# A change to a kernel

A Trainium2 kernel in Tile. Each change is traced through the code before it is run; then its result is given, and at the end why.

## The inputs

From the reference program:

~~~python
D_MODEL = 2048
BATCH = 1
SEQ = 128
DEPTH = 2
DEC_BATCH = 1
DEC_SEQ = 256
PAST_LEN = 128
GRID_W = 64
CONV_WIDTH = 31
CONV_CH = D_MODEL // 2
N_HEADS_B = 8
HEAD_DK = 128
HEAD_DV = 128
KEY_DIM = N_HEADS_B * HEAD_DK
VAL_DIM = N_HEADS_B * HEAD_DV
SHORT_CONV = 3
CHUNK = 64
EPS = 1e-6
IN_SPLITS = (CONV_CH, CONV_CH, CONV_CH, KEY_DIM, KEY_DIM, VAL_DIM, VAL_DIM,
             2 * N_HEADS_B, 2 * N_HEADS_B, D_MODEL, D_MODEL)
IN_WIDTH = 3 * CONV_CH + 2 * KEY_DIM + 2 * VAL_DIM + 4 * N_HEADS_B + 2 * D_MODEL
kernel_name = "hybrid_conformer_gdn_diffusion_step"
_first_inputs = setup_inputs
_narrow_inputs = setup_inputs
~~~

The reference program's inputs, by name, type and shape:

~~~text
x_prompt: float32 [1, 128, 2048]
x_sample: float32 [1, 256, 2048]
state_delta: float32 [1, 2, 2, 8, 128, 128]
c: float32 [1, 2048]
c_ctx: float32 [2048]
w_mod: float32 [2, 2048, 6144]
b_mod: float32 [2, 6144]
norm_g: float32 [2, 2048]
w_in: float32 [2, 2048, 11296]
conv_a_w: float32 [2, 31, 1024]
conv_a_b: float32 [2, 1024]
ln_a_g: float32 [2, 1024]
ln_a_b: float32 [2, 1024]
w_pa: float32 [2, 1024, 2048]
conv_qkv_w: float32 [2, 3, 3072]
a_log: float32 [2, 2, 8]
dt_bias: float32 [2, 2, 8]
head_norm_g: float32 [2, 128]
w_pb: float32 [2, 1024, 2048]
w_o: float32 [2, 2048, 2048]
final_norm_g: float32 [2048]
~~~

## The kernel

This version passes the check below. Parts that the changes do not touch are left out, as marked.

~~~python
from contextlib import ExitStack
import concourse.bass as bass
import concourse.tile as tile
from concourse import mybir
from concourse._compat import with_exitstack
F32 = mybir.dt.float32
F32R = mybir.dt.float32r
I32 = mybir.dt.int32
AF = mybir.ActivationFunctionType
ALU = mybir.AluOpType
P = 128
D = 2048
KT = D // P
NTOK = 384
NB = 3
CTX = slice(0, 128)
LAT = slice(128, 384)
DEPTH = 2
H = 8
NI = 6
CW = 31
GW = 64
EPS = 1e-6
NEG = -1.0e30
POOL = 4
OPEN = 18
WT = 5
NA = 3
DX = 7
DY = 5
DZ = 12
TP = 33
PD = 4
CX = 4
HNA = 2
MG = 0.3
WL = 1.5
SAME = 0.125
CROSS = 0.2
SLACK = 0.2
RAW_J = (6, 12)
EARLY_J = (1, 2, 4, 6, 8, 10, 11, 12, 14)
START = ("", "eFEE", "FEEE", "FEEE", "FEEE", "FEE", "FEE", "FEE", "F")
FILL = 0.0
PAR = [("norm_g", 16), ("b_mod", 48), ("conv_w", 8 * CW), ("conv_b", 8), ("ln_g", 8),
       ("ln_b", 8), ("cqkv", 24 * 3), ("hn_g", 1), ("a_log", 16), ("dt_bias", 16)]
PAR_OFF = {}
_o = 0
for _n, _w in PAR:
    PAR_OFF[_n] = (_o, _o + _w)
    _o += _w
NPAR = _o
CST = [("ident", 128), ("mask_f", 128), ("mask_b", 128), ("xmask", 64), ("hmask", 32), ("lowneg", 1), ("hsel", 2),
       ("ones", 128), ("sel32", 32), ("sel2", 2)]
CST_OFF = {}
_o = 0
for _n, _w in CST:
    CST_OFF[_n] = (_o, _o + _w)
    _o += _w
NCST = _o
@with_exitstack
def hybrid_step_kernel(ctx: ExitStack, tc: tile.TileContext, x_in, cvec, w_mod, w_modt, w_first, w_in, w_ba,
                       w_p, w_o, params, fin_g, state, consts, tris, y_out, st_out):
    nc = tc.nc
    ctx.enter_context(tc.manual_schedule())
    clock = {"pe": 0.0, "dve": 0.0, "act": 0.0, "pool": 0.0, "sp": 0.0, "dma": 0.0}
    pull = [lambda t: False]
    port = {"dve": [], "pool": []}
    booked = {}
    last = [0.0]
    def size(ap):
        n = 1
        for v in ap.shape[1:]:
            n *= v
        return n
    def region(ap):
        dims = list(ap.ap)
        pst, pn = dims[0]
        off = ap.offset
        f = sum(abs(st) * (n - 1) for st, n in dims[1:]) + 1
        if pst == 0 or ap.tensor.name.startswith(("in_", "out_", "dd", "dx", "gdram", "gpart", "x_spill")):
            return 0, 128, 0, 1 << 30
        return off // pst, off // pst + pn, off % pst, off % pst + f
    def ready(e, outs, ins):
        t = 0.0
        for aps, wr in ((ins, False), (outs, True)):
            for ap in aps:
                a, b, c, d = region(ap)
                for r in booked.get(ap.tensor.name, ()):
                    if r[0] < b and a < r[1] and r[2] < d and c < r[3]:
                        for fin, eng in ((r[4], r[5]), (r[6], r[7]))[:2 if wr else 1]:
                            if eng == e:
# ... lines 93 to 97 left out
    def port_free(e, t):
        for a, b in port["pool" if e == "dve" else "dve"]:
            if a <= t < b:
                return b
        return t
    def on_port(e, ins):
        return e == "pool" or not any(x.tensor.name.startswith(("pm", "pg", "px")) for x in ins)
    def book(e, cost, outs, ins, latency=0.0):
        start = max(clock[e], ready(e, outs, ins))
        if e in port and on_port(e, ins):
            start = port_free(e, start)
            port[e] = port[e][-40:] + [(start, start + cost)]
# ... lines 110 to 127 left out
    def aps(*a):
        return [x for x in a if isinstance(x, bass.AP)]
    def act(out, in_, func, **k):
        rows_ = aps(k.get("scale"), k.get("bias"))
        c = (0.05 if in_.tensor.name.startswith("p") else 0.093) + 0.093 * len(rows_) + size(in_) * 0.834e-3
        book("act", c, [out] + aps(k.get("accum_out")), [in_] + rows_)
        return nc.scalar.activation(out, in_, func, **k)
    array = [(128, True, True)]
    def mm_(out, lhsT, rhs, start, stop):
        n = size(rhs)
        rows_, cols = lhsT.shape[0], size(lhsT)
        if rhs.dtype == F32R:
            c = (n + 32) / 2400.0
        elif rows_ == 128 and cols == 128:
            c = max(n, 120) / 600.0 + 0.01
        elif rows_ == 128:
            c = n / 2400.0 + 0.01
        else:
            c = 0.03 if rows_ == 32 else 0.05
        shape = (rows_, cols > 32, cols > 64)
        if shape != array[0]:
            c += 0.1
            array[0] = shape
        book("pe", c, [out], [lhsT, rhs])
        return nc.tensor.matmul(out, lhsT, rhs, start=start, stop=stop)
    def transpose(out, in_):
        book("pe", 0.11, [out], [in_])
        nc.tensor.transpose(out, in_, ident)
    filler = []
    filling = [False]
    def one_fill():
        while filler:
            filling[0] = True
            try:
                return next(filler[0]) != "wait"
            except StopIteration:
                filler.pop(0)
            finally:
                filling[0] = False
        return False
# ... lines 168 to 172 left out
            def start():
                t = max(ready(e, outs, ins), clock[e])
                return port_free(e, t) if on_port(e, ins) else t
# ... lines 176 to 182 left out
    stt = vec(nc.vector.scalar_tensor_tensor)
    tt = vec(nc.vector.tensor_tensor)
# ... lines 185 to 189 left out
    vsum = vec(nc.vector.tensor_reduce)
    ptt = vec(nc.gpsimd.tensor_tensor, 2.1e-3, "pool", 0.25)
    pset = vec(lambda out, value: nc.gpsimd.memset(out, value), 1e-3, "pool", 0.05)
    def dma(out, in_, q="sp", after=0.0):
        eng = {"sp": nc.sync, "act": nc.scalar, "pool": nc.gpsimd}[q]
        t = clock[q] = max(clock[q], ready(q, [out], [in_]), after)
        n = 1
        for v in out.shape:
            n *= v
        fin = t + n * 4 / 250e3
        if n >= 16384 and in_.tensor.name.startswith("in_"):
            fin = clock["dma"] = max(clock["dma"], t) + n * 4 / 365e3
        book(q, 1.0 if q == "pool" else 0.35, [out], [in_], fin - t + 2.0)
        eng.dma_start(out=out, in_=in_)
    cpool = ctx.enter_context(tc.tile_pool(name="cpool", bufs=1))
    lpool = ctx.enter_context(tc.tile_pool(name="lpool", bufs=1))
    wpool = ctx.enter_context(tc.tile_pool(name="wpool", bufs=3))
    big = ctx.enter_context(tc.tile_pool(name="big", bufs=36))
    tmp = ctx.enter_context(tc.tile_pool(name="tmp", bufs=7))
    hpool = ctx.enter_context(tc.tile_pool(name="hpool", bufs=8))
    sub = ctx.enter_context(tc.tile_pool(name="sub", bufs=1))
    sml = ctx.enter_context(tc.tile_pool(name="sml", bufs=2))
    dram = ctx.enter_context(tc.tile_pool(name="dram", bufs=1, space=bass.MemoryType.DRAM))
    ps_m = ctx.enter_context(tc.tile_pool(name="ps_m", bufs=3, space=bass.MemoryType.PSUM))
    ps_g = ctx.enter_context(tc.tile_pool(name="ps_g", bufs=4, space=bass.MemoryType.PSUM))
    ps_x = ctx.enter_context(tc.tile_pool(name="ps_x", bufs=1, space=bass.MemoryType.PSUM))
    def t2(shape, dt=F32):
        return big.tile(list(shape), dt, tag="t2", name="t2")
    def t1(shape=(P, NTOK), dt=F32):
        return tmp.tile(list(shape), dt, tag="t1", name="t1")
    def h1(shape):
        return hpool.tile(list(shape), F32, tag="h1", name="h1")
    def sm(n, shape, bufs=2):
        return sml.tile(list(shape), F32, tag=n, name=n, bufs=bufs)
    def pm():
        return ps_m.tile([P, NTOK], F32, tag="pm", name="pm")
    banks = []
    def bank_free(n):
        rs = booked.get(n, ())
        return max(max(r[4], r[6]) for r in rs) if any(r[7] for r in rs) else 1e9
    def pg(shape):
        t = ps_g.tile(list(shape), F32, tag="pg", name="pg")
        n = t.tensor.name
        if len(banks) < 4:
            banks.append(n)
        else:
            i = min(range(4), key=lambda j: bank_free(banks[j]))
            f = bank_free(banks[i])
            if f < 1e9:
                booked[n] = [[0, 128, 0, 1 << 30, f, "free", f, ""]]
            banks[i] = n
        return t
    def enough(need):
        return 4 - len(banks) + sum(bank_free(n) + CROSS <= clock["pe"] for n in banks) >= need
    def px(shape):
        return ps_x.tile(list(shape), F32, tag="px", name="px")
    def blk(ap):
        return ap.rearrange("p (b i) -> p b i", b=NB)
    cst = cpool.tile([P, NCST], F32, name="cst")
    par = [cpool.tile([P, NPAR], F32, name=f"par{l}") for l in range(DEPTH)]
    fing = cpool.tile([P, KT], F32, name="fing")
    cv = cpool.tile([P, KT, 2], F32, name="cv")
    def C(n):
        a, b = CST_OFF[n]
        return cst[:, a:b]
    def PR(l, n):
        a, b = PAR_OFF[n]
        return par[l][:, a:b]
# ... lines 258 to 261 left out
    x_spill = dram.tile([KT, P, NTOK], F32, name="x_spill")
    parts = {}
    gpart = dram.tile([DEPTH * 88, P, NTOK], F32, name="gpart")
    gdram = [dram.tile([48, P], F32, name=f"gdram{l}") for l in range(DEPTH)]
    csil = cpool.tile([P, KT, 32], F32, name="csil")
    cth = cpool.tile([P, KT, 2], F32, name="cth")
# ... lines 268 to 270 left out
    stt(out=csil[:, :, 0:2], in0=cth, scalar=1.0, in1=cv, op0=ALU.add, op1=ALU.mult)
    modt = [cpool.tile([P, 48, 2], F32, name=f"modt{l}") for l in range(DEPTH)]
    amul = [cpool.tile([P, KT, 2], F32, name=f"amul{l}") for l in range(DEPTH)]
    ghalf = [cpool.tile([P, KT, 2], F32, name=f"ghalf{l}") for l in range(DEPTH)]
    cqh = [PR(l, "cqkv").rearrange("p (a b) -> p a b", b=3) for l in range(DEPTH)]
    cwh = [PR(l, "conv_w").rearrange("p (a b) -> p a b", b=CW) for l in range(DEPTH)]
    def halve(l):
        for n in ("cqkv", "conv_w", "ln_g", "ln_b"):
            ts(out=PR(l, n), in0=PR(l, n), scalar1=0.5, scalar2=None, op0=ALU.mult)
# ... lines 280 to 282 left out
    def need_dma(n):
        while dma_at[0] < min(n, len(halves)):
            h = halves[dma_at[0]]
            h["w"] = wpool.tile([P, 8, P], F32, tag="w32", name="w32", bufs=NW32)
            i = dma_at[0]
            for a, b, src in h["src"] if isinstance(h["src"], list) else ((0, 8, h["src"]),):
                dma(out=h["w"][:, a:b, :], in_=src, after=halves[i - NW32]["freed"] if i >= NW32 else 0.0)
            dma_at[0] += 1
    def convert(h):
        h["hi"] = wpool.tile([P, 8, P], F32R, tag="whi", name="whi", bufs=LA + 1)
        h["lo"] = wpool.tile([P, 8, P], F32R, tag="wlo", name="wlo", bufs=LA + 1)
        act(h["hi"], h["w"], AF.Copy)
    def low_part(h):
        f = ptt if h["pool"] else tt
        f(out=h["lo"], in0=h["w"], in1=h["hi"].bitcast(F32), op=ALU.subtract)
        h["free"] = True
        h["freed"] = clock["pool" if h["pool"] else "dve"] + CROSS
    lowering = [False]
    def next_low():
        h = halves[low_at[0]]
        low_at[0] += 1
        lowering[0] = True
        low_part(h)
        lowering[0] = False
    def one_low(t):
        if low_at[0] >= conv_at[0] or lowering[0] or halves[low_at[0]]["pool"]:
            return False
        h = halves[low_at[0]]
        if port_free("dve", max(clock["dve"], ready("dve", [h["lo"]], [h["w"], h["hi"]]))) >= t - SLACK:
            return False
        next_low()
        return True
    pull[0] = one_low
    def low_parts():
        while low_at[0] < conv_at[0]:
            next_low()
    def weights(cur):
        while conv_at[0] < min(cur + LA + 1, len(halves)):
            i = conv_at[0]
            if i >= NW32 and not halves[i - NW32].get("free"):
                break
            need_dma(i + 1)
            if i > cur and ready("act", [], [halves[i]["w"]]) > max(clock["act"], clock["pe"]) + CX:
                break
            convert(halves[i])
# ... lines 328 to 330 left out
        n = dma_at[0]
        while n < len(halves) and n < conv_at[0] + NW32 and (n < NW32 or halves[n - NW32].get("free")):
            n += 1
        need_dma(n)
    def mm3(acc, h, i, pair, first, last):
        hi, lo = h["hi"][:, i, :], h["lo"][:, i, :]
        mm_(acc, hi, pair[:, 0, :], start=first, stop=False)
        mm_(acc, hi, pair[:, 1, :], start=False, stop=False)
        mm_(acc, lo, pair[:, 0, :], start=False, stop=last)
    def split(pair, src, hi_act=True, lo_eng=None):
        if hi_act:
            act(pair[:, 0, :], src, AF.Copy)
        else:
            vcopy(out=pair[:, 0, :], in_=src)
        (lo_eng or tt)(out=pair[:, 1, :], in0=src, in1=pair[:, 0, :].bitcast(F32), op=ALU.subtract)
    tasks = []
    def spawn(gen, wait=0):
        t = [gen, wait, "v", 1]
        tasks.append(t)
        return t
    def phase(ph):
        for t in list(tasks):
            if t[2] != ph:
                continue
            if ph == "p" and (clock["pe"] < t[1] or not enough(t[3])):
                continue
            if ph == "v" and t[1] > 0:
                t[1] -= 1
                if t[1] > 0:
                    continue
            last[0] = 0.0
            try:
                r = next(t[0])
            except StopIteration:
                tasks.remove(t)
                continue
            matrix = isinstance(r, str)
            t[2] = "p" if matrix else "v"
            t[1] = max(last[0], clock["dve"], clock["act"]) + MG if matrix else (r or 1)
            t[3] = int(r[1:] or 1) if matrix else 1
    def settle(done):
        while not done():
            while one_fill():
                pass
            phase("v")
            clock["pe"] += 1.0
            for e in ("dve", "act"):
                clock[e] = max(clock[e], clock["pe"])
            phase("p")
    def fill():
        while clock["dve"] < clock["pe"] + FILL and one_fill():
            pass
    pending = []
    evicting = [iter(())]
    def finish_eviction():
        for _ in evicting[0]:
            pass
    def flush():
        finish_eviction()
        while pending:
            for _ in pending.pop(0)() or ():
                pass
    def slot(cur, mms):
        phase("v")
        finish_eviction()
        while len(pending) > PD:
            for _ in pending.pop(0)() or ():
                pass
        g = evicting[0] = (pending.pop(0)() if pending else None) or iter(())
        next(g, None)
        low_parts()
        if cur is not None:
            weights(cur)
        load_mods()
        next(g, None)
        mms()
        fill()
        phase("p")
    def mod_job(l, cs):
        w = []
        def load(n):
            for a in ((0, 3, 6), (9, 12, 15))[n]:
                b = min(a + 3, KT)
                t = t2([P, 3, 2, P])
                dma(out=t[:, 0:b - a], in_=w_mod[cs[0]][:, a:b])
                w.append(t)
        def run():
            v = pg([P, 2, P])
            for q in range(2):
                def mms(q=q):
                    for k in range(8 * q, 8 * q + 8):
                        g = 32 * (k % 4)
                        mm_(v[g:g + 32], csil[:, k, :], w[k // 3][:, k % 3], start=(k < 4), stop=(k >= 12))
                slot(last_half[0], mms)
            live[0] -= 6
            spawn(finish(v))
        def finish(v):
            vs = t1([P, 2, P])
            act(vs, v, AF.Copy)
            yield "p"
            o = pg([P, 2, 2])
            for i in range(2):
                mm_(o[:, i, :], vs[:, i, :], C("sel2"), start=True, stop=True)
            yield
            for i, c in enumerate(cs):
                tt(out=modt[l][:, c, :], in0=o[:, i, :],
                   in1=PR(l, "b_mod")[:, c:c + 1].to_broadcast([P, 2]), op=ALU.add)
                if 16 <= c < 32:
                    k = c - 16
                    stt(out=amul[l][:, k, :], in0=modt[l][:, c, :], scalar=1.0,
                        in1=PR(l, "norm_g")[:, k:k + 1].to_broadcast([P, 2]), op0=ALU.add, op1=ALU.mult)
            while "v" not in rs_x:
                yield
            make_hn(l, k)
            live[0] += 1 - (k % 2)
            yield "p"
            ba_mm(k)
            hn_done.add(k)
        return {"w": w, "load": [lambda n=n: load(n) for n in range(2)], "run": run}
    live = [KT // 2 + 1]
    last_half = [-1]
    loads, n_loads = [], [0]
    def load_mods(n=0):
        while n_loads[0] < len(loads) and (
                n_loads[0] < n or live[0] + 3 <= TP and clock["dma"] < clock["pe"] + (DX if n_loads[0] < DZ else DY)):
            loads[n_loads[0]]()
            n_loads[0] += 1
            live[0] += 3
    hn_done = set()
    mod_done = set()
    def mod_rows(groups):
        items = [(l, c) for l, c0, n in groups for c in range(c0, c0 + n)]
        todo = [(kh, l, c) for kh in range(2) for l, c in items]
        tiles = {}
        def load(i):
            if i < len(todo):
                kh, l, c = todo[i]
                tiles[i] = sub.tile([P, 1024], F32, tag="ax", name="wm", bufs=NA)
                dma(out=tiles[i], in_=w_modt[16 * l + (c if l else c - 32), kh],
                    after=clock["dve"] + CROSS if i >= NA else 0.0)
        bc = {}
        def rows_of(kh):
            t = [[pg([P, 4, P]) for _ in range(2)] for _ in range(2)]
            for v in range(2):
                for q in range(2):
                    yield "p0"
                    for i in range(4):
                        k = 8 * kh + 4 * q + i
                        transpose(t[v][q][:, i, :], csil[:, k, v:v + 1].to_broadcast([P, P]))
                    yield
            bc[kh] = [[x.rearrange("p a b -> p (a b)") for x in y] for y in t]
# ... lines 482 to 484 left out
        part = lpool.tile([P, 48, 2, 4], F32, tag="part", name="part", bufs=1)
        junk = px([P, 512])
        for i, (kh, l, c) in enumerate(todo):
            if i % len(items) == 0:
                spawn(rows_of(kh))
                while kh not in bc:
                    yield "wait"
            w = tiles.pop(i)
            while ready("dve", [], [w]) + WL > clock["dve"]:
                yield "wait"
            for v in range(2):
                for q in range(2):
                    wq = w[:, 512 * q:512 * q + 512]
                    stt(out=wq if v else junk, in0=wq, scalar=1.0, in1=bc[kh][v][q],
                        op0=ALU.mult, op1=ALU.mult, accum_out=part[:, i % len(items), v, 2 * kh + q:2 * kh + q + 1])
                    yield
            load(i + NA)
            for gl, c0, n in groups:
                if kh == 1 and (l, c) == (gl, c0 + n - 1):
                    sl, i0 = slice(c0, c0 + n), items.index((l, c0))
                    m = modt[l][:, sl, :]
                    vsum(out=m, in_=part[:, i0:i0 + n], axis=mybir.AxisListType.X, op=ALU.add)
                    tt(out=m, in0=m, in1=PR(l, "b_mod")[:, sl].unsqueeze(2).to_broadcast([P, n, 2]), op=ALU.add)
                    if c0 <= 16 < c0 + n:
                        stt(out=amul[l], in0=modt[l][:, 16:32, :], scalar=1.0,
                            in1=PR(l, "norm_g").unsqueeze(2).to_broadcast([P, KT, 2]), op0=ALU.add, op1=ALU.mult)
                    if c0 + n == 48:
                        ts(out=ghalf[l], in0=modt[l][:, 32:48, :], scalar1=0.5, scalar2=None, op0=ALU.mult)
                    mod_done.add((l, c0))
    def sumsq(dst, src, first, eng):
        if first:
            act(dst, src, AF.Square)
        else:
            s = t1()
            act(s, src, AF.Square)
            eng(out=dst, in0=dst, in1=s, op=ALU.add)
    def rsqrt(x, tag, n=NB):
        y, t = sm(tag, [P, NB])[:, 0:n], sm(tag + "t", [P, NB])[:, 0:n]
        k = 0.375
        ts(out=y.bitcast(I32), in0=x.bitcast(I32), scalar1=-0.5, scalar2=1597463007.0, op0=ALU.mult, op1=ALU.add)
        tt(out=t, in0=x, in1=y, op=ALU.mult)
        stt(out=t, in0=t, scalar=-0.5 * k, in1=y, op0=ALU.mult, op1=ALU.mult)
        stt(out=y, in0=t, scalar=1.5 * k, in1=y, op0=ALU.add, op1=ALU.mult)
        tt(out=t, in0=x, in1=y, op=ALU.mult)
        stt(out=t, in0=t, scalar=1.0 / (k * k), in1=y, op0=ALU.mult, op1=ALU.mult)
        stt(out=t, in0=t, scalar=-10.0 / 3, in1=t, op0=ALU.add, op1=ALU.mult)
        stt(out=y, in0=t, scalar=5.0, in1=y, op0=ALU.add, op1=ALU.mult)
        return y
    def rows(acc, n, out, more=None):
        s = pg([P, NB])
        for b in range(NB):
            mm_(s[:, b:b + 1], blk(acc)[:, b, :], ones[:, 0:1], start=True, stop=more is None)
            if more is not None:
                mm_(s[:, b:b + 1], blk(more)[:, b, :], ones[:, 0:1], start=False, stop=True)
        yield
        m = sm("rm", [P, NB])
        ts(out=m, in0=s, scalar1=1.0 / n, scalar2=EPS, op0=ALU.mult, op1=ALU.add)
        r = rsqrt(m, "rr")
        yield "p"
        o = pg([P, NB, P])
        for b in range(NB):
            transpose(o[:, b, :], r[:, b:b + 1].to_broadcast([P, P]))
        yield
        out.append(t1())
        rs_x["ps"] = o.rearrange("p b i -> p (b i)")
        act(out[0], rs_x["ps"], AF.Copy)
    def now(gen):
        for _ in gen:
            pass
    hn = [None] * KT
    xt = [None] * KT
    xpair = [None] * (KT // 2)
    acc_x = {}
    rs_x = {}
    def load_x0():
        for k2 in range(KT // 2):
            x = t2([P, 2, NTOK])
            dma(out=x, in_=x_in[2 * k2:2 * k2 + 2].rearrange("k p n -> p k n"))
            xt[2 * k2], xt[2 * k2 + 1] = x[:, 0, :], x[:, 1, :]
        acc = tmp.tile([P, NTOK], F32, tag="acc", name="accx", bufs=1)
        for k in range(KT):
            sumsq(acc, xt[k], k == 0, tt)
        acc_x["v"] = acc
    ba = {}
    raw, open_next = {}, []
    def make_raws():
        while (1, 0) not in mod_done:
            yield
        for k in range(8):
            while xt[k] is None:
                yield
            h = t1([P, NTOK + 2])
            for s, sl in ((0, CTX), (1, LAT)):
                act(h[:, sl], xt[k][:, sl], AF.Copy, scale=amul[1][:, k, s:s + 1])
            vcopy(out=h[:, NTOK:], in_=modt[1][:, k, :])
            raw[k] = t2([P, 2, NTOK + 2], F32R)
            split(raw[k], h, False, ptt)
            yield
    def load_ba(l):
        ba["w"] = t2([P, KT, 32])
        dma(out=ba["w"], in_=w_ba[l])
    def make_hn(l, k, lo_eng=ptt):
        if k == 0:
            if l:
                load_ba(l)
            ba["ps"] = px([P, NTOK])
        u, h = t1(), t1()
        for s, sl in ((0, CTX), (1, LAT)):
            stt(out=u[:, sl], in0=xt[k][:, sl], scalar=amul[l][:, k, s:s + 1], in1=rs_x["ps" if l else "v"][:, sl],
                op0=ALU.mult, op1=ALU.mult)
            act(h[:, sl], u[:, sl], AF.Identity, bias=modt[l][:, k, s:s + 1])
        hn[k] = t2([P, 2, NTOK], F32R)
        split(hn[k], h, False, lo_eng)
    def ba_mm(k):
        if k % 4 < 3:
            return
        for half in range(2):
            for i in range(k - 3, k + 1):
                g = 32 * (i % 4)
                mm_(ba["ps"][g:g + 32, :], ba["w"][:, i, :], hn[i][:, half, :].bitcast(F32),
                    start=(i < 4 and half == 0), stop=(i >= 12 and half == 1))
    gd = {}
    def gates_small(l):
        bas = t1()
        act(bas, ba["ps"], AF.Copy)
        tri = t2([P, 6, P])
        dma(out=tri, in_=tris)
        yield "p"
# ... lines 613 to 616 left out
        def hdb(t):
            return t.rearrange("p (h d b) -> p b d h", h=H, d=2)
        def L(n):
            return lpool.tile([P, 48], F32, tag=n, name=n, bufs=1)
        work = t1([P, 8, 48])
        tokv = tok.rearrange("p b (s d h) -> p s b d h", s=2, d=2)
        be, al = work[:, 0], work[:, 1]
# ... lines 624 to 629 left out
        al3 = al.rearrange("p (c b) -> p c b", b=NB)
        tt(out=al3, in0=al3, in1=PR(l, "dt_bias").unsqueeze(2).to_broadcast([P, 16, NB]), op=ALU.add)
        ab, e, z, w, p_ = [work[:, i] for i in range(2, 7)]
        stt(out=ab, in0=al, scalar=-1.0, in1=al, op0=ALU.mult, op1=ALU.max)
# ... lines 634 to 636 left out
        vrecip(out=z, in_=z)
        tt(out=z, in0=z, in1=e, op=ALU.mult)
        tt(out=w, in0=z, in1=z, op=ALU.mult)
        ts(out=p_, in0=w, scalar1=1.0 / 15, scalar2=None, op0=ALU.mult)
        for n in range(6, 0, -1):
# ... lines 642 to 645 left out
        stt(out=p_, in0=p_, scalar=1.0, in1=z, op0=ALU.add, op1=ALU.mult)
        ts(out=al, in0=al, scalar1=0.0, scalar2=None, op0=ALU.max)
        stt(out=al, in0=p_, scalar=2.0, in1=al, op0=ALU.mult, op1=ALU.add)
        ea = lpool.tile([P, 16], F32, tag="ea", name="ea", bufs=1)
        act(ea, PR(l, "a_log"), AF.Exp)
        g = work[:, 7]
        stt(out=g.rearrange("p (c b) -> p c b", b=NB), in0=al3, scalar=-1.0,
            in1=ea.unsqueeze(2).to_broadcast([P, 16, NB]), op0=ALU.mult, op1=ALU.mult)
        gv = g.rearrange("p (h d b) -> p h d b", h=H, d=2)
        yield "p2"
# ... lines 656 to 660 left out
        mm_(gl, ones, g, start=True, stop=True)
        yield
        G, eG, neG, kd, eGL = L("G"), L("eG"), L("neG"), L("kd"), L("eGL")
        def dhb(t):
            return t.rearrange("p (h d b) -> p d h b", h=H, d=2)
# ... lines 666 to 677 left out
        gts = lpool.tile([48, P], F32, tag="gts", name="gts", bufs=1)
# ... lines 679 to 696 left out
        stt(out=out, in0=blk(th), scalar=1.0, in1=blk(y), op0=ALU.add, op1=ALU.mult)
    def head_stats(l, hd):
# ... lines 699 to 722 left out
        tt(out=irk, in0=sk, in1=rsqrt(sk, "rk0"), op=ALU.mult)
        vrecip(out=rk, in_=sk)
        tt(out=bp, in0=gd["beta"][:, 6 * h:6 * h + 6].rearrange("p (d b) -> p d b", d=2),
           in1=rk.unsqueeze(1).to_broadcast([P, 2, NB]), op=ALU.mult)
        tt(out=wk, in0=bp, in1=gd["kd"][:, 6 * h:6 * h + 6].rearrange("p (d b) -> p d b", d=2), op=ALU.mult)
# ... lines 728 to 736 left out
        hd["dec"] = dec
    def head_prep(hd, vs):
        while "dec" not in hd:
            yield
# ... lines 741 to 757 left out
    def invert(l, hd):
        NF = 3
# ... lines 760 to 768 left out
        stt(out=dc, in0=df[:, :, 16:32], scalar=C("hsel")[:, 1:2], in1=dc, op0=ALU.mult, op1=ALU.add)
        yield
        dd = dram.tile([NI, P, 16], F32, tag="dd", name="dd", bufs=2)
        dma(out=dd.rearrange("n p j -> p n j"), in_=dc)
        yield 2
        NS = 8 * NI
        ax = sub.tile([NS, 16, 16], F32, tag="ax", name="ax", bufs=NA)
        dma(out=ax, in_=dd.rearrange("n (g i) j -> (n g) i j", g=8))
        pset(out=ax.rearrange("p i j -> p (i j)")[:, 0:256:17], value=1.0)
        for j in range(15):
            n, m = 15 - j, j + 1
            o = sub.tile([NS, 64], F32, tag="o", name="o", bufs=1)
# ... lines 781 to 784 left out
        dx = dram.tile([NS, 16, 16], F32, tag="dx", name="dx", bufs=2)
# ... lines 786 to 792 left out
        U = [h1([P, NF, P]) for _ in range(2)]
# ... lines 794 to 803 left out
        tt(out=x32.rearrange("p n (e c) -> p n e c", e=2), in0=xc.unsqueeze(2).to_broadcast([P, NI, 2, 16]),
           in1=C("hmask").rearrange("p (e c) -> p e c", e=2).unsqueeze(1).to_broadcast([P, NI, 2, 16]), op=ALU.mult)
# ... lines 806 to 808 left out
        def diag(q):
            return slice(32 * q, 32 * q + 32)
# ... lines 811 to 831 left out
        stt(out=x32[:, :, 0:16], in0=xp, scalar=C("lowneg"), in1=x32[:, :, 0:16], op0=ALU.mult, op1=ALU.add)
        x64, xt64 = h1([P, NI, 64]), h1([P, NI, 64])
        tt(out=x64.rearrange("p n (e c) -> p n e c", e=2), in0=x32.unsqueeze(2).to_broadcast([P, NI, 2, 32]),
           in1=C("xmask").rearrange("p (e c) -> p e c", e=2).unsqueeze(1).to_broadcast([P, NI, 2, 32]), op=ALU.mult)
        vtrans(out=xt64.rearrange("p n (e c) -> p (n e) c", e=2), in_=x64.rearrange("p n (e c) -> p (n e) c", e=2))
        yield "p2"
        def A(d, n):
            return ap[d][:, n, 0, :]
        def part(p):
            return slice(64 * p, 64 * p + 32), slice(64 * p + 32, 64 * p + 64), slice(64 * p, 64 * p + 64)
# ... lines 842 to 886 left out
    def col(n, h, d, b):
        c = 6 * h + 3 * d + b
        return gd[n][:, c:c + 1]
    def head_out(l, hd, ont):
# ... lines 891 to 895 left out
        def states(blocks, S):
            sq = [pg([P, 2, P]) for _ in range(2)]
            for d, b in blocks:
                for n in range(2):
                    mm_(sq[d][:, n, :], kq[:, b, n, :], S[d], start=True, stop=True)
            return sq
        def vnew(rhs, blocks):
            p = pg([P, 2, P])
            for d, b in blocks:
                mm_(p[:, d, :], U[d][:, b, :], rhs[d], start=True, stop=True)
            return p
        def take(p, blocks, scaled=True):
            v = sm("vpp", [P, 2, P], 3)
            act(v, p, AF.Copy)
            if not scaled:
                return v, None
            k = sm("vk", [P, 2, P], 2)
            for d, b in blocks:
                act(k[:, d, :], p[:, d, :], AF.Identity, scale=wk[:, d, b:b + 1])
            return v, k
        def update(k, blocks):
            p = pg([P, 2, P])
            for d, b in blocks:
                mm_(p[:, d, :], kv[:, 0, b, :], k[:, d, :], start=True, stop=True)
            return p
        def resid(sq, blocks):
            r = sm("r", [P, 2, P], 2)
            for d, b in blocks:
                stt(out=r[:, d, :], in0=sq[d][:, 0, :], scalar=col("neG", h, d, b), in1=kv[:, 1, b, :],
                    op0=ALU.mult, op1=ALU.add)
            return r
# ... lines 927 to 971 left out
        yield
        tt(out=ot[:, 1:3, :], in0=o, in1=ot[:, 1:3, :], op=ALU.add)
        ms = sm("ms", [P, NB])
        for b in range(NB):
            jk = sm("jk", [P, P], 1)
            act(jk, ot[:, b, :], AF.Square, accum_out=ms[:, b:b + 1])
        yield
        m2 = sm("m2", [P, NB])
        stt(out=m2, in0=ms, scalar=1.0 / 128, in1=hd["cq"], op0=ALU.mult, op1=ALU.add)
# ... lines 981 to 988 left out
        yield
        act(ont, pt.rearrange("p b i -> p (b i)"), AF.Identity, scale=PR(l, "hn_g"))
    def layer(l):
        L = []
# ... lines 993 to 995 left out
        def main(src, handler):
            def run(hs, at):
                acc = pm()
                for q in range(4):
                    def mms(q=q):
                        for k in range(4 * q, 4 * q + 4):
                            mm3(acc, hs[k // 8], k % 8, hn[k], k == 0, k == KT - 1)
                    slot(at + q // 2, mms)
                pending.append(lambda: handler(acc))
            return {"src": [src[:, 0:8, :], src[:, 8:16, :]], "run": run}
        rooms, more, in_h1 = [8], [], set()
        def room(c):
            if rooms[0]:
                rooms[0] -= 1
                in_h1.add(c)
                return h1([P, NTOK])
            if not more:
                t = t2([P, 2, NTOK])
                live[0] += 1
                more.extend([t[:, 0, :], t[:, 1, :]])
            return more.pop()
        def early_job(spans):
            def run(hs, at):
                n0, todo = 0, []
                for c, k0, k1 in spans:
                    todo += [(c, k, n0 + k - k0, k == k0, k == k1 - 1) for k in range(k0, k1)]
                    n0 += k1 - k0
                accs = {}
                for q in range(2):
                    def mms(q=q):
                        for c, k, n, a, b in todo[4 * q:4 * q + 4]:
                            if a:
                                accs[c] = pg([P, NTOK])
                            mm3(accs[c], hs[0], n, hn[k], a, b)
                    slot(at, mms)
                    for c, k, n, a, b in todo[4 * q:4 * q + 4]:
                        if b:
                            pending.append(lambda c=c, k=k: keep(c, k + 1, accs[c]))
            def keep(c, k, acc):
                if c in parts:
                    tt(out=parts[c], in0=parts[c], in1=acc, op=ALU.add)
                else:
                    parts[c] = room(c)
                    act(parts[c], acc, AF.Copy)
                if k == 8:
                    rooms[0] += c in in_h1
                    dma(out=gpart[c], in_=parts.pop(c), q="pool")
            n0, src = 0, []
            for c, k0, k1 in spans:
                src.append((n0, n0 + k1 - k0, w_in[l, c][:, k0:k1, :]))
                n0 += k1 - k0
            return {"src": [src], "run": run}
        def raw_job(c):
            def run(hs, at):
                acc = pg([P, NTOK + 2])
                for q in range(4):
                    def mms(q=q):
                        for k in (2 * q, 2 * q + 1):
                            mm3(acc, hs[0], k, raw[k], k == 0, k == 7)
                    slot(at, mms)
                pending.append(lambda: spawn(keep(acc)) and None)
            def keep(acc):
                t = t1([P, NTOK + 2])
                act(t, acc, AF.Copy)
                while "v" not in rs_x:
                    yield
                ptt(out=t[:, 0:NTOK], in0=t[:, 0:NTOK], in1=rs_x["v"], op=ALU.mult)
                yield
                for s, sl in ((0, CTX), (1, LAT)):
                    act(t[:, sl], t[:, sl], AF.Identity, bias=t[:, NTOK + s:NTOK + s + 1])
                dma(out=gpart[88 * l + c], in_=t[:, 0:NTOK], q="pool")
            return {"src": [w_in[l, c][:, 0:8, :]], "run": run}
        def late_gates(j):
            cs = [56 + j, 72 + j]
            def run(hs, at):
                for w in range(2):
                    acc = pm()
                    sg[j, w] = t1()
                    dma(out=sg[j, w], in_=gpart[88 * l + cs[w]])
                    for q in range(2):
                        def mms(q=q):
                            for k in range(4 * q, 4 * q + 4):
                                mm3(acc, hs[w], k, hn[8 + k], k == 0, k == 7)
                        slot(at + w, mms)
                    pending.append(lambda w=w, acc=acc: end(w, acc))
            def end(w, acc):
                t = sg[j, w]
                tt(out=t, in0=acc, in1=t, op=ALU.add)
                act(t, t, AF.Tanh, scale=0.5)
            return {"src": [w_in[l, c][:, 8:16, :] for c in cs], "run": run}
        def head(h, vs):
            yield from head_prep(hds[h], blk(vs))
            yield from invert(l, hds[h])
            if h % 2 == 0:
                st["ont"] = t2([P, 2, NTOK])
            o = st["ont"][:, h % 2, :]
            yield from head_out(l, hds[h], o)
            ont[h] = o
        def on_k(h):
            def f(ps):
                hds[h] = {"h": h, "kq": t2([P, NB, 2, P])}
                yield from conv3(l, ps, 8 + h, hds[h]["kq"][:, :, 0, :])
            return f
        def on_q(h):
            def f(ps):
                yield from conv3(l, ps, h, hds[h]["kq"][:, :, 1, :])
                spawn(head_stats(l, hds[h]), 1)
            return f
        def on_v(h):
            def f(ps):
                vs = t1()
                yield from conv3(l, ps, 16 + h, blk(vs))
                spawn(head(h, vs), 1)
            return f
        def on_glu(t):
            def f(ps):
                st["th"] = t1()
                act(st["th"], ps, AF.Tanh, scale=0.5)
            return f
        def on_val(t):
            def f(ps):
                x = t1()
                stt(out=x, in0=st["th"], scalar=1.0, in1=ps, op0=ALU.add, op1=ALU.mult)
                if ("cu", t // 2) not in st:
                    st["cu", t // 2] = t2([P, 2, NTOK])
                cu[t] = st["cu", t // 2][:, t % 2, :]
                filler.append(conv31(t, x, cu[t]))
            return f
        order = [4, 0, 5, 1, 6, 2, 3, 7]
        def conv31(t, x, y):
# ... lines 1126 to 1150 left out
            if t == order[0]:
                st["sum"] = tmp.tile([P, NTOK], F32, tag="acc", name="lnsum", bufs=1)
# ... lines 1153 to 1156 left out
        def lnorm():
# ... lines 1158 to 1165 left out
            acc = tmp.tile([P, NTOK], F32, tag="acc", name="lnsum", bufs=1)
# ... lines 1167 to 1191 left out
            def rest():
                stt(out=y, in0=th, scalar=1.0, in1=y, op0=ALU.add, op1=ALU.mult)
                yield
                while other() is None:
                    yield
                tt(out=y, in0=y, in1=other(), op=ALU.mult)
                pair = t2([P, 2, NTOK], F32R)
                act(pair[:, 0, :], y, AF.Copy)
                yield
                tt(out=pair[:, 1, :], in0=y, in1=pair[:, 0, :].bitcast(F32), op=ALU.subtract)
                dst[t] = pair
            spawn(rest(), 1)
        def on_z(t):
            return lambda ps: silu_times(ps, lambda: ont[t], ob, t)
        def on_az(t):
            return lambda ps: silu_times(ps, lambda: cu[t] if t < st["ln_done"] else None, ua, t)
        def open_layer():
            del rs_x["v"]
            yield from rows_task()
            for a in range(HNA):
                make_hn(l, a, tt)
            st["open"] = True
        def first_half(i):
            def run(hs, at):
                if i == 0:
                    st["acc"] = [pm(), pm(), pm(), pg([P, NTOK])]
                for q in range(2):
                    k = 2 * i + q
                    if l == 0:
                        settle(lambda: k in hn_done)
                    else:
                        settle(lambda: "open" in st)
                        if k + HNA < KT:
                            make_hn(l, k + HNA)
                    def mms(k=k, q=q):
                        if l:
                            ba_mm(k)
                        for n in range(4):
                            mm3(st["acc"][n], hs[0], 4 * q + n, hn[k], k == 0, k == KT - 1)
                    slot(at, mms)
                if i == 7:
                    spawn(gates_small(l))
                    fs = [on_glu(order[0]), on_val(order[0]), on_k(0), on_q(0)]
                    for n in range(4):
                        pending.append(lambda n=n: fs[n](st["acc"][n]))
# ... lines 1237 to 1255 left out
        def on_gate(j, which):
            def f(ps):
                sg[j, which] = t1()
                act(sg[j, which], ps, AF.Tanh, scale=0.5)
            return f
        def split_mg(k):
            mh[k] = t2([P, 2, NTOK], F32R)
            split(mh[k], mg[k], lo_eng=ptt if k % 4 == 1 else None)
        def merge(j):
            def run(hs, at):
                accs = [pm(), pm()]
                for q in range(4):
                    def mms(q=q):
                        src = ua if q < 2 else ob
                        settle(lambda: all(src[4 * (q % 2) + k] is not None for k in range(4)))
                        for k in range(4):
                            kk = 4 * (q % 2) + k
                            mm3(accs[q // 2], hs[q // 2], kk, src[kk], kk == 0, kk == 7)
                    if q == 3:
                        pending.append(lambda: one(accs[0]))
                    if j == KT - 1:
                        for k in ((0, 1, 2), (3, 4, 5), (6, 7, 8), (9, 10, 11))[q]:
                            split_mg(k)
                    slot(at + q // 2, mms)
                pending.append(lambda: two(accs[1]))
            def one(pa):
                if j < 8:
                    mg[j] = h1([P, NTOK])
                else:
                    if j % 2 == 0:
                        st["mg"] = t2([P, 2, NTOK])
                    mg[j] = st["mg"][:, j % 2, :]
                stt(out=mg[j], in0=sg.pop((j, 0)), scalar=1.0, in1=pa, op0=ALU.add, op1=ALU.mult)
            def two(pb):
                tb = sg.pop((j, 1))
                stt(out=tb, in0=tb, scalar=1.0, in1=pb, op0=ALU.add, op1=ALU.mult)
                ptt(out=mg[j], in0=mg[j], in1=tb, op=ALU.add)
                if j == KT - 1:
                    for k in (12, 13, 14, 15):
                        split_mg(k)
# ... lines 1296 to 1302 left out
        def outp(j):
            def run(hs, at):
                if j == 0:
                    settle(lambda: (l, 32) in mod_done)
                if j % 2 == 0:
                    st["x"] = t2([P, 2, NTOK])
                    src = x_in if l == 0 else x_spill
                    dma(out=st["x"], in_=src[j:j + 2].rearrange("k p n -> p k n"))
                xp = st["x"]
                if l == DEPTH - 1 and j == KT - 1:
                    return close(hs, at, xp)
                a = pm()
                for q in range(4):
                    def mms(q=q):
                        for k in range(4 * q, 4 * q + 4):
                            mm3(a, hs[k // 8], k % 8, mh[k], k == 0, k == KT - 1)
                    slot(at + q // 2, mms)
                pending.append(lambda: resid(a, xp))
            def resid(a, xp):
# ... lines 1322 to 1326 left out
                if j == 0:
                    acc_x["v"] = tmp.tile([P, NTOK], F32, tag="acc", name="accx", bufs=1)
# ... lines 1329 to 1341 left out
            def close(hs, at, xp):
# ... lines 1343 to 1345 left out
                for s, sl in ((0, CTX), (1, LAT)):
                    a = pm()
                    for q in range(4):
                        def mms(q=q):
                            for k in range(4 * q, 4 * q + 4):
                                mm3(a[:, sl], hs[k // 8], k % 8, mh[k][:, :, sl], k == 0, k == KT - 1)
# ... lines 1352 to 1361 left out
            def finish(s, sl, a):
                xo, c0, nb = xt[j], sl.start // P, (sl.stop - sl.start) // P
                stt(out=xo[:, sl], in0=a[:, sl], scalar=ghalf[l][:, j, s:s + 1], in1=xo[:, sl],
                    op0=ALU.mult, op1=ALU.add)
                sq = t1()
                act(sq[:, sl], xo[:, sl], AF.Square)
                act(xo[:, sl], xo[:, sl], AF.Copy, scale=fing[:, j:j + 1])
                yield
                t = pg([P, nb])
                for b in range(nb):
                    for n, v in enumerate((acc_x["v"], sq)):
                        mm_(t[:, b:b + 1], blk(v)[:, c0 + b, :], ones[:, 0:1], start=n == 0, stop=n == 1)
                m = sm("rm", [P, NB])
                ts(out=m[:, 0:nb], in0=t, scalar1=1.0 / D, scalar2=EPS, op0=ALU.mult, op1=ALU.add)
                r = rsqrt(m[:, 0:nb], "rr", nb)
                yield
                o = pg([P, nb, P])
                for b in range(nb):
                    transpose(o[:, b, :], r[:, b:b + 1].to_broadcast([P, P]))
                rs = o.rearrange("p b i -> p (b i)")
                far = t1()
                if s:
                    act(far[:, sl], rs, AF.Copy)
                for n, i in enumerate((0, 3, 1, 2, 6, 4, 5, 7) if s else range(8)):
                    pool = s and i in (3, 6)
                    for k in (2 * i, 2 * i + 1):
                        (ptt if pool else tt)(out=xt[k][:, sl], in0=xt[k][:, sl], in1=far[:, sl] if pool else rs,
                                              op=ALU.mult)
                    dma(out=y_out[2 * i:2 * i + 2][:, :, sl].rearrange("k p n -> p k n"), in_=xpair[i][:, :, sl],
                        q="act" if s and n % 2 else "sp")
                    if n == 3 and not s:
                        yield
            def store(xp):
                yield
                dma(out=x_spill[j - 1:j + 1].rearrange("k p n -> p k n"), in_=xp)
# ... lines 1397 to 1400 left out
    def rows_task():
        rs, more = [], acc_x.pop("more", None)
        yield "p"
        while ready("pe", [], aps(acc_x["v"], more)) > clock["pe"]:
            yield "p"
        yield from rows(acc_x["v"], D, rs, more)
        rs_x["v"] = rs[0]
    (f0, l0, early_job, _), (f1, l1, open_layer, raw_job) = layer(0), layer(1)
    cs = [56 + 16 * which + j for j in EARLY_J for which in range(2)]
    at = {c: 0 for c in cs}
    def next_spans(top):
        spans, left = [], 8
        while left:
            begun = [c for c in cs if 0 < at[c] < 8]
            fresh = [c for c in cs if at[c] == 0 and len(begun) < OPEN]
            c = max(begun + fresh[:1], key=lambda c: min(top, 8) - at[c])
            n = min(left, min(top, 8) - at[c])
            spans.append((c, at[c], at[c] + n))
            at[c] += n
            left -= n
            assert n > 0
        return spans
# ... lines 1423 to 1453 left out
        last_half[0] = j["at"] - 1
# ... lines 1455 to 1478 left out
def _consts():
# ... lines 1480 to 1482 left out
    def put(n, v):
        a, b = CST_OFF[n]
        c[:, a:b] = v
# ... lines 1486 to 1495 left out
    put("sel32", np.tile(np.eye(32), (4, 1)))
# ... lines 1497 to 1502 left out
def _tris():
    import numpy as np
    m, i = np.arange(P)[:, None], np.arange(P)[None, :]
    f, b = (m <= i) * 1.0, (m >= i) * 1.0
    t = [f - (m <= 63), b - (m >= 64), f, b, m > i, m < i]
    return np.ascontiguousarray(np.stack(t, axis=1).astype(np.float32).reshape(P, 6, P))
def _first(w):
    import numpy as np
    cols = (8 + 4, 4, 32, 24)
    f = np.stack([w[:, :, P * c:P * c + P] for c in cols], axis=2)
    f = f.reshape(DEPTH, 8, 2, P, 4, P).transpose(0, 1, 3, 2, 4, 5)
    return np.ascontiguousarray(f.reshape(DEPTH, 8, P, 8, P))
def _chunks(w, n):
    import numpy as np
    d, k, m = w.shape
    return np.ascontiguousarray(w.reshape(d, k // P, P, m // n, n).transpose(0, 3, 2, 1, 4))
def _lay_out(a):
    import numpy as np
    def ch(v, *rest):
        return np.swapaxes(v.reshape(DEPTH, -1, P), 1, 2)
# ... lines 1523 to 1553 left out
def kernel(**inputs):
# ... lines 1555 to 1560 left out
    for n, v in laid.items():
        arrays[f"in_{n}_dram"] = v
        args.append(nc.dram_tensor(f"in_{n}_dram", v.shape, mybir.dt.from_np(v.dtype), kind="ExternalInput").ap())
    for i, shape in enumerate(((KT, P, NTOK), (DEPTH, 2, H, P, P))):
        args.append(nc.dram_tensor(f"out_{i}_dram", shape, F32, kind="ExternalOutput").ap())
# ... lines 1566 to 1571 left out
~~~

## The check

Each version is built for the chip and then run in the instruction-level simulator with its race detector on. The run must end, and the outputs must be finite and agree with the reference within bounds. A version can fail by a data race, a semaphore race, a deadlock, NaN or inf, wrong values, a read of memory that it has not written, or a refusal by the build. The simulator fills memory that was never written with NaN and refuses most reads of bytes that still belong to an earlier tile. Tile gives a tile its slot at its first write; tiles of one tag take their slots in the order in which the code first writes them, while other ready work may be reordered; a deadlock over slots is found when the kernel is built. The race detector takes semaphore waits and drains, with what follows from them, as order. Queue order serves between TensorE's matmuls and transposes, except in the row-tile case below; on another engine it does not order a compute instruction's write after an earlier compute instruction's read, whatever the distance. It also counts as data races, when nothing orders them, two engines on one PSUM bank and 32-partition quadrant, reads included; two matmuls from different row tiles of one tiling mode into one bank and quadrant; and two Pool instructions in which different Q7 cores both read or both write the same 16 partitions, the cores being counted from each operand's start partition. A wait on an engine's compute instruction covers its earlier compute instructions. Most reads of SBUF or PSUM bytes last written under another tensor's name are refused, padding included.

## Change 1, to the kernel above

~~~diff
--- before.py
+++ after.py
@@ -31,7 +31,7 @@
 DZ = 12
 TP = 33
 PD = 4
-CX = 4
+CX = 1
 HNA = 2
 MG = 0.3
 WL = 1.5
@@ -40,7 +40,7 @@
 SLACK = 0.2
 RAW_J = (6, 12)
 EARLY_J = (1, 2, 4, 6, 8, 10, 11, 12, 14)
-START = ("", "eFEE", "FEEE", "FEEE", "FEEE", "FEE", "FEE", "FEE", "F")
+START = ("", "eeFE", "FEEE", "FEEE", "FEEE", "FEE", "FEE", "FEE", "F")
 FILL = 0.0
 PAR = [("norm_g", 16), ("b_mod", 48), ("conv_w", 8 * CW), ("conv_b", 8), ("ln_g", 8),
        ("ln_b", 8), ("cqkv", 24 * 3), ("hn_g", 1), ("a_log", 16), ("dt_bias", 16)]
@@ -385,18 +385,23 @@
     def finish_eviction():
         for _ in evicting[0]:
             pass
+        evicting[0] = ()
     def flush():
         finish_eviction()
         while pending:
             for _ in pending.pop(0)() or ():
                 pass
+    def free_bank():
+        while len(banks) == 4 and min(map(bank_free, banks)) >= 1e9 and (pending or evicting[0]):
+            finish_eviction()
+            evicting[0] = (pending.pop(0)() if pending else None) or ()
     def slot(cur, mms):
         phase("v")
         finish_eviction()
         while len(pending) > PD:
             for _ in pending.pop(0)() or ():
                 pass
-        g = evicting[0] = (pending.pop(0)() if pending else None) or iter(())
+        g = evicting[0] = iter((pending.pop(0)() if pending else None) or ())
         next(g, None)
         low_parts()
         if cur is not None:
@@ -415,30 +420,29 @@
                 dma(out=t[:, 0:b - a], in_=w_mod[cs[0]][:, a:b])
                 w.append(t)
         def run():
+            free_bank()
             v = pg([P, 2, P])
-            for q in range(2):
-                def mms(q=q):
-                    for k in range(8 * q, 8 * q + 8):
-                        g = 32 * (k % 4)
-                        mm_(v[g:g + 32], csil[:, k, :], w[k // 3][:, k % 3], start=(k < 4), stop=(k >= 12))
-                slot(last_half[0], mms)
+            def mms():
+                for k in range(KT):
+                    g = 32 * (k % 4)
+                    mm_(v[g:g + 32], csil[:, k, :], w[k // 3][:, k % 3], start=(k < 4), stop=(k >= 12))
+            slot(last_half[0], mms)
             live[0] -= 6
             spawn(finish(v))
         def finish(v):
             vs = t1([P, 2, P])
             act(vs, v, AF.Copy)
             yield "p"
-            o = pg([P, 2, 2])
+            o = pg([P, 2, P])
             for i in range(2):
-                mm_(o[:, i, :], vs[:, i, :], C("sel2"), start=True, stop=True)
+                transpose(o[:, i, :], vs[:, i, :])
             yield
-            for i, c in enumerate(cs):
-                tt(out=modt[l][:, c, :], in0=o[:, i, :],
-                   in1=PR(l, "b_mod")[:, c:c + 1].to_broadcast([P, 2]), op=ALU.add)
-                if 16 <= c < 32:
-                    k = c - 16
-                    stt(out=amul[l][:, k, :], in0=modt[l][:, c, :], scalar=1.0,
-                        in1=PR(l, "norm_g")[:, k:k + 1].to_broadcast([P, 2]), op0=ALU.add, op1=ALU.mult)
+            k = cs[0]
+            m = modt[l][:, k:k + 17:16, :]
+            vsum(out=m, in_=o.rearrange("p i (g c) -> p i c g", g=4)[:, :, 0:2, :], axis=mybir.AxisListType.X, op=ALU.add)
+            tt(out=m, in0=m, in1=PR(l, "b_mod")[:, k:k + 17:16].unsqueeze(2).to_broadcast([P, 2, 2]), op=ALU.add)
+            stt(out=amul[l][:, k, :], in0=modt[l][:, 16 + k, :], scalar=1.0,
+                in1=PR(l, "norm_g")[:, k:k + 1].to_broadcast([P, 2]), op0=ALU.add, op1=ALU.mult)
             while "v" not in rs_x:
                 yield
             make_hn(l, k)
@@ -557,14 +561,20 @@
     acc_x = {}
     rs_x = {}
     def load_x0():
+        big_x = []
         for k2 in range(KT // 2):
             x = t2([P, 2, NTOK])
             dma(out=x, in_=x_in[2 * k2:2 * k2 + 2].rearrange("k p n -> p k n"))
             xt[2 * k2], xt[2 * k2 + 1] = x[:, 0, :], x[:, 1, :]
-        acc = tmp.tile([P, NTOK], F32, tag="acc", name="accx", bufs=1)
-        for k in range(KT):
-            sumsq(acc, xt[k], k == 0, tt)
-        acc_x["v"] = acc
+            big_x.append(x)
+        acc = t2([P, 2, NTOK])
+        for k in range(0, KT, 2):
+            x = big_x[k // 2]
+            s = t2([P, 2, NTOK]) if k else acc
+            act(s, x, AF.Square)
+            if k:
+                tt(out=acc, in0=acc, in1=s, op=ALU.add)
+        acc_x["v"], acc_x["more"] = acc[:, 0, :], acc[:, 1, :]
     ba = {}
     raw, open_next = {}, []
     def make_raws():
@@ -1025,6 +1035,7 @@
                     def mms(q=q):
                         for c, k, n, a, b in todo[4 * q:4 * q + 4]:
                             if a:
+                                free_bank()
                                 accs[c] = pg([P, NTOK])
                             mm3(accs[c], hs[0], n, hn[k], a, b)
                     slot(at, mms)
~~~

### Trace

**Step 1. The hunks.**
- `CX` 4→1: the look-ahead limit in `weights`; tags `whi`, `wlo`.
- `START[1]` "eFEE"→"eeFE": the job order string.
- `finish_eviction` sets `evicting[0] = ()`; new `free_bank()`; `slot` wraps `g` in `iter(...)`.
- `mod_job.run`: `free_bank()`, then one `slot` of 16 matmuls instead of two of 8; `v` stays `pg [P,2,P]`.
- `mod_job.finish`: `o` grows from `[P,2,2]` to `[P,2,P]` (tag `pg`); two transposes replace the `sel2` matmuls; `vsum`, `tt`, `stt` write `modt[l][:, k:k+17:16, :]` and `amul`.
- `load_x0`: `acc` moves from tag `acc` to a `t2 [P,2,NTOK]`; seven more `t2` tiles `s`; `acc_x["more"]` is set.
- `early_job`: `free_bank()` before each new `pg` accumulator.

**Step 2. `CX`.** It appears in `if i > cur and ready(...) > max(...) + CX: break`. The guard `i > cur` keeps the break away from the current half, so only look-ahead conversions come later. `whi`/`wlo` keep `bufs=LA + 1`, and the loop bound `cur + LA + 1` is unchanged. Later conversion holds fewer slots, not more.

**Step 3. `START`.** The lines that read the letters (1423 to 1453) are left out. The new string has two "e", one "F", one "E"; the old one had one "e", one "F", two "E". The length is the same. `next_spans` ends in `assert n > 0`, and whether the earlier placement of a span job trips it cannot be formed from the printed lines.

**Step 4. Eviction helpers.** Does `next(g, None)` get an iterator? `iter(generator)` returns the generator and `iter(())` an empty iterator, so it does. `for _ in ()` is legal. In `free_bank`, trip 1 drains the current eviction and pops one handler. If the handler is `keep`, it runs at once and returns None, so `evicting[0] = ()`. If it is a generator such as `on_k`'s `f`, it is stored unstarted. The next trip or the next `slot` runs it through `finish_eviction()`. Each trip empties `evicting` or shortens `pending`, so the loop ends. Called inside `mms`, it exhausts the same object as `g`, and `slot` makes no `next(g)` call after `mms()`. `pending` is still popped first-in first-out, so handler order holds.

**Step 5. `pg` slots in `mod_job.run`.** Tag `pg` has four slots. In the old code `v` was allocated, then two slots ran, with `phase("p")` between the halves. Now `v = pg(...)` is followed by `slot`, whose pre-`mms` work is `phase("v")`, evictions, `low_parts`, `weights`, `load_mods`. Can a `pg` tile be first written there? The printed first writes of `pg` tiles in tasks follow a `yield "p"` (with or without a count); `finish` in `outp`, which is not a spawned task, belongs to the last layer. `v`'s 16 matmuls are contiguous on TensorE and its reader `act(vs, v, AF.Copy)` is spawned right after. The open time of `v` shrinks.

**Step 6. Accumulation in `v`.** k=0..3 start groups at partitions 0, 32, 64, 96; k=4 adds at 0; k=15 stops at 96. The Trainium skill, "PSUM — Partial Sum Buffer", states that a first matmul clears the bits only over its bank and the quadrants it writes. The four groups sit in four quadrants, so they do not clear each other. `lhsT = csil[:, k, :]` has 128 rows, so these are column tiles of one row tile. All 128 partitions × 256 columns are written, and `vs` is filled whole.

**Step 7. Transposes.** `vs[:, i, :]` is `[128,128]` fp32 in SBUF; `o[:, i, :]` is 128 fp32 columns; `o` is 1 KiB per partition, inside one 2 KiB bank. The same page says packed transposes in one bank are fine because nothing accumulates. Result: `o[m, i, p] = vs[p, i, m]` with p = 32g + c, where `vs[32g+c, i, m]` is the partial sum over k ≡ g mod 4 for column c of `csil`. Columns 2..31 of `csil` were already read by the unchanged matmul; their writer (lines 268 to 270) is left out. Were they non-finite, the old 128-partition contraction with `sel2` would have produced NaN, so they are finite.

**Step 8. The reduction.** `"p i (g c) -> p i c g", g=4` gives `[P,2,32,4]`; `[:, :, 0:2, :]` gives `[P,2,2,4]` with steps 128, 1, 32. Reducing X sums the four g, giving `[P,2,2]` indexed (i, c). This is the full sum over k for both condition vectors. The output `modt[l][:, k:k+17:16, :]` picks rows k and k+16: k=0 gives 0, 16; k=7 gives 7, 23; k=15 gives 15, 31, within 48. Is `cs = [k, 16+k]`? The call is left out. The old loop set `k = c - 16` from the entry in 16..31 and used it for `make_hn(l, k)`, which reads `modt[l][:, k, ...]` as bias. The load indexes `w_mod[cs[0]]` for a pair. These lines agree with `cs[0] = k`. One PSUM input and an SBUF output on VectorE are legal. `b_mod[:, k:k+17:16]` broadcast to `[P,2,2]` matches `m`. `amul` reads row 16+k after `tt` wrote it; Tile tracks that read-after-write.

**Step 9. PSUM readers.** `v` is read by ScalarE only and `o` by VectorE only, each a separate tile in its own bank. No two reading engines meet in one of these tiles.

**Step 10. `load_x0` values.** k=0 squares `big_x[0]` (tiles 0, 1) into `acc`; k=8 adds tiles 8, 9; k=14 adds 14, 15. Half 0 sums even tiles, half 1 odd tiles. `rows_task` pops `"more"`, and `rows` runs `start=True, stop=False` on `acc`, then `start=False, stop=True` on `more` into `s[:, b]`. The pair for b finishes before b+1 starts; b+1's start clears bits, not data. The total covers all 16 tiles, divided by D. `blk` on `acc[:, 0, :]` splits 384 contiguous columns into 3×128. The pop removes `"more"`, so layer 1 does not inherit it. The launch order of `load_x0` and `rows_task` is in left-out lines; `acc_x["v"]` was already set at this point of the code.

**Step 11. `t2` slots.** Size: `[P,2,NTOK]` is 3072 bytes, below `raw`'s 3088, so slots do not grow. Count: 36 slots. At the start there are 8 `x` tiles, `acc`, up to 7 `s`, and `ba["w"]`: 17. Each `s` is released after its `tt`, which depends on `act`, the `x` DMA and the earlier writes of `acc`. `acc` lives until `rows`. `live` starts at `KT // 2 + 1` = 9 and does not count `acc`; `load_mods` admits loads while `live + 3 <= TP` = 33, so the real count is at most 34 while `acc` lives. If weight loads were written before `load_x0`, the `s` tiles still cycle through the spare slots, and their releases wait on nothing later. Forced loads (`n_loads[0] < n`) are called from left-out lines. Tag `acc` loses its first tile, which removes one slot wait for `lnsum`.

**Step 12. `early_job`.** `free_bank()` emits `keep` readers before a fifth `pg` tile is written, which removes slot cycles. With `pending` empty it returns at once and behaves as before. `keep` for column c still runs in span order, so `parts[c]` is created before it is added to, and `gpart[c]` is stored at `k == 8`.

**Step 13. Weighing.** No certain fault was found. The riskiest new access is the strided `vsum` into `modt[l][:, k:k+17:16, :]`, closed by `k = cs[0]` and the index trace of step 8. The remaining risk is a slot deadlock or an assertion from the new `START` order, which rests on left-out lines; `free_bank()` and the margin of 36 against 34 work against it. The forecast is a pass.

Verdict before the run: it passes the check (chance of passing: 70 in 100).

### Result

The version passed the check.

## Why change 1 passed

A near version deadlocked:

~~~text
DeadlockException: Deadlock detected!
Tile pg_454 (needed by I-455, InstMatmult from kernel.py::155) is waiting for a slot of tag 'pg' (without tag= or offset=, a tile's tag is its name) of pool 'ps_g' (bufs=4); all of that tag's slots are held by pg_413, pg_417, pg_421, pg_431.
If the tiles on a line above must be live at the same time, raise bufs= for their tag or give some of them another tag.
  line 1570, in kernel: with tile.TileContext(nc) as tc:
~~~

From that version to this one:

~~~diff
--- before.py
+++ after.py
@@ -386,4 +386,5 @@
         for _ in evicting[0]:
             pass
+        evicting[0] = ()
     def flush():
         finish_eviction()
@@ -391,4 +392,8 @@
             for _ in pending.pop(0)() or ():
                 pass
+    def free_bank():
+        while len(banks) == 4 and min(map(bank_free, banks)) >= 1e9 and (pending or evicting[0]):
+            finish_eviction()
+            evicting[0] = (pending.pop(0)() if pending else None) or ()
     def slot(cur, mms):
         phase("v")
@@ -397,5 +402,5 @@
             for _ in pending.pop(0)() or ():
                 pass
-        g = evicting[0] = (pending.pop(0)() if pending else None) or iter(())
+        g = evicting[0] = iter((pending.pop(0)() if pending else None) or ())
         next(g, None)
         low_parts()
@@ -416,4 +421,5 @@
                 w.append(t)
         def run():
+            free_bank()
             v = pg([P, 2, P])
             def mms():
@@ -1030,4 +1036,5 @@
                         for c, k, n, a, b in todo[4 * q:4 * q + 4]:
                             if a:
+                                free_bank()
                                 accs[c] = pg([P, NTOK])
                             mm3(accs[c], hs[0], n, hn[k], a, b)
~~~

The weak place is tag `pg`, which has four slots (`bufs=4`). The deciding rule comes from the check and the message: a tile waits at its first write until a slot's holder is released.

In `early_job`, each span start runs `accs[c] = pg([P, NTOK])`. Four entries of `todo` can open four accumulators in one `slot`. Their readers, `keep`, only join `pending` after that slot. The next `slot` pops down to `PD` = 4 and then one more, so several banks can stay unread while new tiles are written.

The near version met this while being built: `pg_454`, needed by the transpose `I-455` (`kernel.py::155`), found the slots held by `pg_413`, `pg_417`, `pg_421` and `pg_431`. The spacing of four among the first three fits one tile plus the three matmuls of `mm3`, so these are likely `early_job` accumulators. The message does not name the blocked readers.

`free_bank()` closes it. While all four banks have no booked reader (`min(map(bank_free, banks)) >= 1e9`), it runs pending handlers, so a reader is issued before the fifth tile's first matmul. It stands before both `accs[c] = pg(...)` and `v = pg([P, 2, P])`; either call alone is not run.

The earlier kernel lacked it and passed.

On a chip. No chip run of this version is shown, and a pass in the simulator leaves that open.

The trace in hindsight. Step 12 named the mechanism: `free_bank()` issues `keep` readers before a fifth `pg` tile is written.

One sentence of step 12 is false: "With `pending` empty it returns at once". The condition is `(pending or evicting[0])`, and inside `mms` `evicting[0]` is an iterator, which is truthy. With four unread banks it makes one trip and drains the running eviction.

Step 13 called the strided `vsum` the riskiest access and named a slot deadlock as the remaining risk; the near version failed that way, on `pg` slots, while the 36 against 34 margin concerns `t2`. Step 11's "at most 34 while `acc` lives" is too low as a bound: `live` does not count the `s` tiles either, and they are live together with `acc`.

Steps 3, 7, 8 (`cs[0] = k`), 10 and 11 rested on left-out lines. The pass settles the `assert n > 0`, the pairing of k with k+16, and the `t2` count.

To carry over. When a change reorders jobs whose PSUM accumulators are read by deferred handlers, count how many tiles of the tag can be written before any reader is issued and compare with `bufs`. Check that each allocation that can exceed it issues a reader first, or that no holder's reader depends on work behind the new tile's first write.
